# A change to a kernel

A Trainium2 kernel in raw Bass for eight cores. Each change is traced through the code before it is run; then its result is given, and at the end why.

## The inputs

From the reference program:

~~~python
D_MODEL = 1024
BATCH = 32
SEQ = 2048
DEPTH = 1
DEC_BATCH = 32
DEC_SEQ = 16
PAST_LEN = 2048
CHUNK = 64
LRU_WIDTH = D_MODEL // 2
ATTN_WIDTH = D_MODEL - LRU_WIDTH
HEAD_DIM = 64
N_HEADS = ATTN_WIDTH // HEAD_DIM
N_LRU_BLOCKS = 8
LRU_BLOCK = LRU_WIDTH // N_LRU_BLOCKS
CONV_WIDTH = 4
LRU_C = 8.0
LEFT_CHUNKS = 8
BAND = (LEFT_CHUNKS + 1) * CHUNK
MAX_REL = 128
D_FF = ((8 * D_MODEL // 3 + 255) // 256) * 256
IN_COLS = 2 * LRU_WIDTH + 3 * ATTN_WIDTH
EPS = 1e-6
CACHE_ROWS = min(LEFT_CHUNKS * CHUNK, PAST_LEN)
def setup_inputs(seed: int = 0) -> dict:
    key = jax.random.key(seed)
    ks = jax.random.split(key, 24)
    f32 = jnp.float32
    def nrm(k, shape, s):
        return s * jax.random.normal(k, shape, f32)
    u = jax.random.uniform(ks[14], (DEPTH, LRU_WIDTH), f32, 0.9, 0.999)
    s = u ** (1.0 / LRU_C)
    lam = jnp.log(s) - jnp.log1p(-s)
    return {
        'x_prompt': nrm(ks[0], (BATCH, SEQ, D_MODEL), 1.0),
        'x_sample': nrm(ks[1], (DEC_BATCH, DEC_SEQ, D_MODEL), 1.0),
        'state_conv': nrm(ks[2], (DEPTH, DEC_BATCH, CONV_WIDTH - 1, LRU_WIDTH), 1.0),
        'state_lru': nrm(ks[3], (DEPTH, DEC_BATCH, LRU_WIDTH), 0.5),
        'cache_k': nrm(ks[4], (DEPTH, DEC_BATCH, CACHE_ROWS, N_HEADS, HEAD_DIM), 1.0),
        'cache_v': nrm(ks[5], (DEPTH, DEC_BATCH, CACHE_ROWS, N_HEADS, HEAD_DIM), 1.0),
        'norm_mix': 1.0 + nrm(ks[6], (DEPTH, D_MODEL), 0.05),
        'w_in': nrm(ks[7], (DEPTH, D_MODEL, IN_COLS), D_MODEL ** -0.5),
        'conv_w': nrm(ks[8], (DEPTH, CONV_WIDTH, LRU_WIDTH), CONV_WIDTH ** -0.5),
        'conv_b': nrm(ks[9], (DEPTH, LRU_WIDTH), 0.02),
        'lru_wa': nrm(ks[10], (DEPTH, N_LRU_BLOCKS, LRU_BLOCK, LRU_BLOCK), LRU_BLOCK ** -0.5),
        'lru_ba': nrm(ks[11], (DEPTH, LRU_WIDTH), 0.02),
        'lru_wx': nrm(ks[12], (DEPTH, N_LRU_BLOCKS, LRU_BLOCK, LRU_BLOCK), LRU_BLOCK ** -0.5),
        'lru_bx': nrm(ks[13], (DEPTH, LRU_WIDTH), 0.02),
        'lru_lambda': lam,
        'rel_bias': nrm(ks[15], (DEPTH, N_HEADS, 2 * MAX_REL + 1), 0.1),
        'norm_lru_out': 1.0 + nrm(ks[16], (DEPTH, LRU_WIDTH), 0.05),
        'norm_attn_out': 1.0 + nrm(ks[17], (DEPTH, ATTN_WIDTH), 0.05),
        'w_out': nrm(ks[18], (DEPTH, D_MODEL, D_MODEL), D_MODEL ** -0.5),
        'norm_ffn': 1.0 + nrm(ks[19], (DEPTH, D_MODEL), 0.05),
        'w_gate': nrm(ks[20], (DEPTH, D_MODEL, D_FF), D_MODEL ** -0.5),
        'w_up': nrm(ks[21], (DEPTH, D_MODEL, D_FF), D_MODEL ** -0.5),
        'w_down': nrm(ks[22], (DEPTH, D_FF, D_MODEL), D_FF ** -0.5),
        'norm_final': 1.0 + nrm(ks[23], (D_MODEL,), 0.05),
    }
~~~

## The kernel

This version passes the check below. Parts that the changes do not touch are left out, as marked.

~~~python
import numpy as np
from contextlib import ExitStack
import concourse.bass as bass
import concourse.mybir as mybir
from concourse.bass_utils import run_bass_kernel_spmd
F32 = mybir.dt.float32
BF16 = mybir.dt.bfloat16
AF = mybir.ActivationFunctionType
ALU = mybir.AluOpType
D = 1024
LW = 512
DFF = 2816
NF = 22
INC = 2560
EPS = 1e-6
NEG = -30000.0
NCD = dict(allow_slow_non_contiguous=True)
C0 = 0.7978845608028654
C1 = 0.7978845608028654 * 0.044715
B_IN = [0, 1, 2, 3]
B_INV = 4
B_INK = 5
B_OUT = [6, 7]
B_GU = list(range(8, 19))
B_DN = list(range(19, 25))
NBLK = 25
NFW = 5
NMW = 5
NSLOTS = 66
NCAST = 14
SS1, R1, SS2, R2, SS3, R3, SSA, SL0, RL, SCA = (0, 4, 8, 12, 16, 20, 24, 28, 32, 36)
T1C, T2C, T3C, TAC, TLC, RS, SQL = (40, 44, 48, 52, 56, 60, 68)
IN_ORDER = {"p": [0, 1, 4, 5, 2, 3, 6, 7, 8, 9, 10, 11, 12, 13, 14, 15],
            "s": [8, 9, 10, 11, 12, 13, 14, 15, 0, 1, 4, 5, 2, 3, 6, 7]}
def tiles_of(NSEQ, SEQ, NS, DSEQ):
    NT = SEQ // 512
    tiles = []
    for s in range(NSEQ):
        for t in range(NT):
            tiles.append(dict(kind="p", s=s, t=t, nb=4, nr=128, ntok=512, nseg=1, L=512, last=(t == NT - 1),
                              row0=s * SEQ + t * 512, woff=(t % 2) * 512, vblk=[(4 * t + b) % 8 for b in range(4)]))
    tiles.append(dict(kind="s", s=0, t=0, nb=1, nr=NS * DSEQ, ntok=NS * DSEQ, nseg=NS, L=DSEQ, last=True, row0=0,
                      woff=512, vblk=[4]))
    return tiles
def casts_of(late_k):
    gu = [(g, i) for i in range(NF // 2) for g in "gu"]
    order = [("in", i) for i in (0, 2, 1, 3, 4, 5, 6, 7)] + [("v", 0), ("v", 1)] + [("out", i) for i in range(4)]
    ks, dn = [("k", 0), ("k", 1)], [("dn", half, i) for half in range(2) for i in range(6)]
    return order + (gu + dn + ks if late_k else gu[:16] + ks + gu[16:] + dn)
def cast_slots(n):
    at = [(0, -1)] * NCAST + [(0, s) for s in range(15, NSLOTS, 3)]
    return at + [(1, 2 * i) for i in range(n - len(at))]
def units_of(T, NS):
# ... lines 54 to 59 left out
    else:
        for sq in range(NS):
            for hg in range(2):
                out += [(sq, hg, cb, sq == 0 and cb == 0, False) for cb in range(4)]
        out += [(NS, hg, 4, False, True) for hg in range(2)]
    return out
def rounds_of(T, NS):
    us = units_of(T, NS)
    if T["kind"] == "s":
        return [[i, i + 1] for i in range(0, len(us), 2)] + [[]]
    out = []
    for i, (m, hg, kb, fst, lst) in enumerate(us):
        if fst or len(out[-1]) == 3:
            out.append([])
        out[-1].append(i)
    return out + [[]]
def plan_of(T, NS):
    plan = [[] for _ in range(NSLOTS)]
    def put(s, *step):
        plan[s].append(step)
# ... lines 80 to 130 left out
    if prompt:
        for i in range(len(rounds_of(T, NS))):
            first = [step for step in plan[34 + i] if step[0] in ("v", "o")]
            plan[34 + i] = first + [("att", i)] + [step for step in plan[34 + i] if step[0] not in ("v", "o")]
    return plan
def build(NSEQ, SEQ, NS, DSEQ=16):
    nc = bass.Bass("TRN2", target_bir_lowering=False)
    dt = lambda n, s, k="ExternalInput", d=F32: nc.dram_tensor(n, s, d, kind=k).ap()
    xp = dt("x_prompt", [NSEQ * SEQ, D])
    xs = dt("x_sample", [NS * DSEQ, D])
    state_conv = dt("state_conv", [NS, 3, LW])
# ... lines 142 to 162 left out
    O = "ExternalOutput"
# ... lines 164 to 175 left out
    tiles = tiles_of(NSEQ, SEQ, NS, DSEQ)
    J = len(tiles)
    BLK, UN, GRP, KV, LAST = [0], [0], [0], [0], [0]
# ... lines 179 to 184 left out
    GW = [8 * sum(T["last"] * T["nseg"] for T in tiles[:j]) for j in range(J + 1)]
# ... lines 186 to 189 left out
    def chunk(j, s):
        return ("gu"[s % 2], s // 2) if s < 2 * NF else ("d", (s - 2 * NF) // 11, (s - 2 * NF) % 11)
    fturn, mturn, mpos, xturn, fn, mn, mlast = {}, {}, {}, {}, [0] * 4, [0] * 3, 0
    f_loads, m_loads, now = [], [], 0
    def take_f(key, bank):
        fturn[key] = (bank, fn[bank])
        fn[bank] += 1
    def take_m(key, nbank):
        nonlocal mlast
        mlast = (mlast + 1) % nbank
        mturn[key] = (mlast, mn[mlast])
        mpos[key] = now
        mn[mlast] += 1
    xload_at = {}
    for p in range(J + 2):
        for s in range(NSLOTS):
            now += 1
            if p >= 2 and s < tiles[p - 2]["nb"]:
                xturn["n3", p - 2, s] = len(xturn)
            if p < J and 5 <= s < 5 + tiles[p]["nb"]:
                xload_at[p, s - 5] = now
            if 1 <= p <= J:
                j, ck = p - 1, chunk(p - 1, s)
# ... lines 213 to 218 left out
                        for b in range(tiles[j]["nb"]):
# ... lines 220 to 224 left out
            for step in mix(p, s):
# ... lines 226 to 234 left out
                        take_m(("s", p, i), nbank)
                if kind in ("sq1", "sq2"):
                    xturn["t" + kind[2], p, a[0]] = len(xturn)
                if kind == "ckx":
                    xturn["ck", p, a[0], a[1]] = len(xturn)
                if kind == "in" and a[0] % 2 == 0:
                    m_loads.append([(p, "in", a[0] // 2), ("in", p, a[0] + 1)])
                if kind in ("v", "k") and a[0] == 0:
                    for half in range(2):
                        m_loads.append([(p, kind, half), (kind, p, tiles[p]["nb"] - 1)])
                if kind == "o" and a == (0, 0):
                    for half in range(4):
                        m_loads.append([(p, "out", half), ("o", p, tiles[p]["nb"] - 1, 1)])
    xorder = list(xturn)
    casts = casts_of(SEQ >= 1536)
    cast_no = {key: i for i, key in enumerate(casts)}
    cast_at = cast_slots(len(casts))
    castpos = lambda key: NSLOTS * cast_at[cast_no[key]][0] + cast_at[cast_no[key]][1] + 9
    fslot = {l[0]: i for i, l in enumerate(f_loads)}
    mslot = {l[0]: i for i, l in enumerate(m_loads)}
    order = [(max(f_loads[i - NFW][2] if i >= NFW else 0, castpos(f_loads[i][0][1:]) if f_loads[i][0][0] == 0 else 0), 1,
              i, ("f", i)) for i in range(len(f_loads))]
    order += [(mpos[m_loads[i - NMW][1]] if i >= NMW else 0, 0, i, ("m", i)) for i in range(len(m_loads))]
    slot0 = xload_at[J - 1, 0] - 5
    order += [(slot0 + 5, -2, 0, ("state",))]
    for sq in range(NS):
        for half in range(2):
            order += [(slot0 + (28 + 7 * (sq - 1) + half if sq else 10), 2, half, ("ck", sq, half)),
                      (slot0 + (31 + 7 * (sq - 1) + half if sq else 10), 3, half, ("cv", sq, half))]
    order = [o[3] for o in sorted(order, key=lambda o: o[:3])]
    with ExitStack() as es:
        sb = lambda n, s, d=F32: es.enter_context(nc.sbuf_tensor(n, s, d))
        sem = lambda n: es.enter_context(nc.semaphore(n))
        fw = sb("fw", [128, NFW, 2048], BF16)
        mw = sb("mw", [128, NMW, 2048], BF16)
        X = sb("X", [128, 2, 4, D])
        actT = sb("actT", [128, 8, 512], BF16)
        ffnT = sb("ffnT", [128, 8, 512], BF16)
        hT = sb("hT", [128, NF, 512], BF16)
        tmp = sb("tmp", [128, 2, 4, 512])
        upre = sb("upre", [128, 4, 515])
        gbuf = sb("gbuf", [128, 4, 512])
        qT = sb("qT", [128, 8, 512], BF16)
        kT = sb("kT", [128, 4, 1024], BF16)
        vext = sb("vext", [128, 8, 8, 66], BF16)
        ucb = sb("ucb", [128, 2, 512], BF16)
        y2 = sb("y2", [128, 2, 512], BF16)
# ... lines 282 to 289 left out
        gfin = sb("gfin", [128, D])
        gw = sb("gw", [128, 2, 4, 128], BF16)
        ident = sb("ident", [128, 128], BF16)
        turned = sb("turned", [128, 128], BF16)
        ones = sb("ones", [128, 2], BF16)
        cst = sb("cst", [128, 64])
        st = sb("st", [128, 96])
        hprev = sb("hprev", [128, 4, 4])
        tails = sb("tails", [128, 2, 32])
        rowsT = sb("rowsT", [128, 2, 32])
        gains = sb("gains", [128, 3, 8])
        pp = lambda n: es.enter_context(nc.psum_tensor(n, [128, 512], F32))
        psF = [pp("psF%d" % i) for i in range(4)]
        psM = [pp("psM%d" % i) for i in range(3)]
        psO = pp("psO")
        CW = lambda j, c: cst[:, j * 4 + c: j * 4 + c + 1]
        CB = lambda c: cst[:, 16 + c: 17 + c]
        HBA = lambda c: cst[:, 20 + c: 21 + c]
        HBX = lambda c: cst[:, 24 + c: 25 + c]
        C8 = lambda c: cst[:, 28 + c: 29 + c]
        HC8 = lambda c: cst[:, 32 + c: 33 + c]
        EM05 = cst[:, 40:41]
        EP05 = cst[:, 41:42]
        s_x0, s_x = [sem("x0%d" % b) for b in range(4)], [sem("x%d" % b) for b in range(4)]
        s_ext, s_bias, s_gfin, g_mask, d_ident = sem("ext"), sem("bias"), sem("gfin"), sem("g_mask"), sem("d_ident")
        s_cast = [sem("cast%d" % i) for i in range(NCAST)]
        w_in_r = w_in.rearrange("(k p) c -> p k c", p=128)
        w_out_r = w_out.rearrange("(k p) c -> p k c", p=128)
        w_gu_r = {"g": w_gate.rearrange("(k p) c -> p k c", p=128), "u": w_up.rearrange("(k p) c -> p k c", p=128)}
        w_d_r = w_down.rearrange("(k p) c -> p k c", p=128)
        def scratch(key):
            kind, *i = key
            if kind == "dn":
                w = 2048 if i[1] < 5 else 1024
                return wsc[B_DN[i[1]]][:, i[0] * w:(i[0] + 1) * w]
            blk = {"in": B_IN[i[0] // 2 % 4], "v": B_INV, "k": B_INK, "out": B_OUT[i[0] // 2 % 2], "g": B_GU[i[0] % 11],
                   "u": B_GU[i[0] % 11]}[kind]
            h = {"g": 0, "u": 1}.get(kind, i[0] % 2)
            return wsc[blk][:, h * 2048:(h + 1) * 2048]
        def original(key):
            kind, *i = key
            if kind == "dn":
                return w_d_r[:, 4 * i[1]:min(4 * i[1] + 4, NF), i[0] * 512:(i[0] + 1) * 512]
            if kind in "gu":
                return w_gu_r[kind][:, :, i[0] * 256:(i[0] + 1) * 256]
            if kind == "in":
                return w_in_r[:, :, i[0] * 256:(i[0] + 1) * 256]
            if kind == "out":
                return w_out_r[:, 2 * i[0]:2 * i[0] + 2, :]
            c0 = 2048 if kind == "v" else 1536
            return w_in_r[:, 4 * i[0]:4 * i[0] + 4, c0:c0 + 512]
        def cast(g, n):
            if n >= NCAST:
                g.wait_ge(s_cast[n % NCAST], 16 * (n // NCAST))
            w = original(casts[n])
            g.dma_start(out=scratch(casts[n]).rearrange("p (k c) -> p k c", k=w.shape[1]), in_=w).then_inc(s_cast[n % NCAST], 16)
# ... lines 346 to 348 left out
        E8 = scr[0:8, 1, :]
        u_rows, u_misc, u_e8, u_cols, u_cst, u_gains = (sem("u_" + n) for n in ("rows", "misc", "e8", "cols", "cst", "gains"))
        u_clr, u_gst, u_id, u_half, u_lam, u_ext = (sem("u_" + n) for n in ("clr", "gst", "id", "half", "lam", "ext"))
        vectors = [(conv_w.rearrange("j (c p) -> (j c) p", p=128), 0)]
        vectors += [(w.rearrange("(c p) -> c p", p=128), r) for w, r in
                    [(conv_b, 16), (lru_ba, 20), (lru_bx, 24), (lru_lambda, 28),
                     (norm_mix, 32), (norm_ffn, 40), (norm_lru_out, 48), (norm_attn_out, 52)]]
        def setup_sync(sp):
            for w, r in vectors[5:]:
                if r == 32:
                    sp.wait_ge(u_clr, 1)
                sp.dma_start(out=rows[r:r + w.shape[0], :], in_=w).then_inc(u_rows, 16)
            for b in range(4):
                sp.dma_start(out=X[:, 0, b, :], in_=xp[b * 128:(b + 1) * 128, :]).then_inc(s_x0[b], 16)
            sp.wait_ge(u_ext, 2)
            sp.dma_start(out=ext, in_=E8[:, 0:400]).then_inc(s_ext, 16)
        def setup_gpsimd(g):
            for n in range(4):
# ... lines 367 to 427 left out
        block = es.enter_context(nc.Block())
        s_f = [sem("f%d" % i) for i in range(NFW)]
        s_m = [sem("m%d" % i) for i in range(NMW)]
        s_y = [sem("y%d" % b) for b in range(4)]
        s_k, s_v, s_state, s_tail = sem("k"), sem("v"), sem("state"), sem("tail")
        s_ck, s_cv = [sem("ck%d" % h) for h in range(2)], [sem("cv%d" % h) for h in range(2)]
        f_filled = [sem("f_filled%d" % i) for i in range(4)]
        f_taken = [sem("f_taken%d" % i) for i in range(4)]
        m_filled = [sem("m_filled%d" % i) for i in range(3)]
        m_taken = [sem("m_taken%d" % i) for i in range(3)]
        p_pv, p_dn = sem("p_pv"), sem("p_dn")
        a_sq1, a_ucb, a_gsq, a_e1, a_e2, a_tg, a_sqrt, a_sqA, a_sq2, a_tanh, a_sq3, a_cv = (
            sem("a_" + n) for n in ("sq1", "ucb", "gsq", "e1", "e2", "tg", "sqrt", "sqA", "sq2", "tanh", "sq3", "cv"))
        d_xs1, d_cv, d_iu, d_gl, d_b, d_scan, d_yl, d_rc, d_fin, d_ssl, d_yab, d_xs2, d_y, d_ck, d_tail, d_st = (
            sem("d_" + n) for n in ("xs1", "conv", "iu", "gl", "b", "scan", "yl", "rc", "fin", "ssl", "yab", "xs2", "y", "ck", "tail", "st"))
        g_t1, g_r1, g_hist, g_g1, g_g2, g_hp, g_y2, g_rl, g_sql, g_ta, g_sa, g_sca, g_t2, g_r2, g_t3, g_r3, g_z, g_w, g_si, g_yl, g_xs1 = (
            sem("g_" + n) for n in ("t1", "r1", "hist", "g1", "g2", "hp", "y2", "rl", "sql", "ta", "sa", "sca", "t2",
                                    "r2", "t3", "r3", "z", "w", "si", "yl", "xs1"))
        uv = lambda T, c: upre[:, c, 0:T["nseg"] * (3 + T["L"])].rearrange("p (s l) -> p s l", s=T["nseg"])
# ... lines 447 to 450 left out
        V = lambda T, c, k: tmp[:, c % 2, k - 1, 0:T["ntok"]]
        yv = lambda c: gbuf[:, c, :].bitcast(BF16)[:, 0:512]
        def kvst(T, which, b):
            if which == "k":
                return ya[0:T["nr"], b, :]
            return upre[0:T["nr"], b, 3:515] if T["kind"] == "p" else ya[0:T["nr"], 3, :]
# ... lines 457 to 459 left out
        CV = lambda sg: 12 * (sg % 2)
        HV = lambda sg: 24 + 4 * (sg % 2)
        def tail_views(conv, lru, nseg):
            out = []
            for kb in range((nseg + 1) // 2):
                n = min(2, nseg - 2 * kb)
                cr = conv[2 * kb:2 * kb + n].rearrange("s j (c p) -> (s j c) p", p=128)
                hr = lru[2 * kb:2 * kb + n].rearrange("s (c p) -> (s c) p", p=128)
                for g in range(4):
                    out.append((cr[:, 32 * g:32 * g + 32], rowsT[32 * g:32 * g + 12 * n, kb, :]))
                    out.append((hr[:, 32 * g:32 * g + 32], rowsT[32 * g + 24:32 * g + 24 + 4 * n, kb, :]))
            return out
        def wait_filled(e, key):
            e.wait_ge(m_filled[mturn[key][0]], mturn[key][1] + 1)
        def wait_taken(e, key):
            e.wait_ge(m_taken[mturn[key][0]], mturn[key][1] + 1)
        def wait_ffilled(e, key):
            e.wait_ge(f_filled[fturn[key][0]], fturn[key][1] + 1)
        def wait_ftaken(e, key):
            e.wait_ge(f_taken[fturn[key][0]], fturn[key][1] + 1)
        def wait_xsb(e, key):
            i = xturn[key] - 2
            if i >= 0:
                old = xorder[i]
                if old[0] == "n3":
                    e.wait_ge(a_sq3, BLK[old[1]] + old[2] + 1)
                else:
                    wait_filled(e, old)
        @block.tensor
        def _(pe):
            pe.wait_ge(d_ident, 1)
            def free(key):
                if mturn[key][1]:
                    pe.wait_ge(m_taken[mturn[key][0]], mturn[key][1])
                return mturn[key][0]
            def f_free(key):
                if fturn[key][1]:
                    pe.wait_ge(f_taken[fturn[key][0]], fturn[key][1])
                return fturn[key][0]
            def f_loaded(*blk):
                pe.wait_ge(s_f[fslot[blk] % NFW], 16 * (fslot[blk] // NFW + 1))
            def m_loaded(*blk):
                pe.wait_ge(s_m[mslot[blk] % NMW], 16 * (mslot[blk] // NMW + 1))
            def transposes(key, signal, at, nr):
                pe.wait_ge(signal, at)
                t = free(key)
                q = xturn[key] % 2
                for k in range(8):
                    i = pe.transpose(out=bf8(t)[:, k, 0:nr], in_=xsb[0:nr, q, k * 128:(k + 1) * 128],
                                     identity=ident[0:nr, 0:nr])
                i.then_inc(m_filled[t], 1)
            def feed_forward(j, s):
                T = tiles[j]
# ... lines 513 to 526 left out
                else:
# ... lines 528 to 534 left out
                    for b in range(nb):
# ... lines 536 to 541 left out
                        if c == 10:
                            i.then_inc(f_filled[t], 1)
                        elif b == nb - 1 and c % 2:
                            i.then_inc(p_dn, 1)
            def project(p, T, m):
                TS = slice(0, T["ntok"])
                if m == (8 if T["kind"] == "s" else 0):
                    for b in range(T["nb"]):
                        wait_taken(pe, ("t1", p, b))
                if m % 2 == 0:
                    m_loaded(p, "in", m // 2)
                wv = mw[:, mslot[p, "in", m // 2] % NMW, :].rearrange("p (k a c) -> p a k c", k=8, a=2)
                t = free(("in", p, m))
                for k in range(8):
                    i = pe.matmul(psM[t][:, TS], lhsT=wv[:, m % 2, k, :], rhs=actT[:, k, TS], start=(k == 0), stop=(k == 7))
                i.then_inc(m_filled[t], 1)
            def rows(p, T, which, b):
                nr = T["nr"]
                if b == 0:
                    m_loaded(p, which, 0)
                    m_loaded(p, which, 1)
                t = free((which, p, b))
                for k in range(8):
                    wv = mw[:, mslot[p, which, k // 4] % NMW, :].rearrange("p (k c) -> p k c", k=4)
                    i = pe.matmul(psM[t][0:nr, :], lhsT=actT[:, k, b * 128:b * 128 + nr], rhs=wv[:, k % 4, :],
                                  start=(k == 0), stop=(k == 7))
                i.then_inc(m_filled[t], 1)
            def gates(p, T, c):
                TS = slice(0, T["ntok"])
                pe.wait_ge(a_ucb, 4 * p + c + 1)
                for i in range(2):
                    t = free(("ga", p, c, i))
                    pe.matmul(psM[t][:, TS], lhsT=gw[:, i, c, :], rhs=ucb[:, c % 2, TS], start=True,
                              stop=True).then_inc(m_filled[t], 1)
            def squares(p, T, pr):
                nr = T["nr"]
                pe.wait_ge(g_y2, 4 * p + 2 * pr + 2)
                t = free(("ssl", p, pr))
                for b in range(T["nb"]):
                    for q in range(2):
                        i = pe.matmul(psM[t][0:nr, b:b + 1], lhsT=y2[:, q, b * 128:b * 128 + nr], rhs=ones[:, 0:1],
                                      start=(q == 0), stop=(q == 1), skip_group_check=True)
                i.then_inc(m_filled[t], 1)
            def scores(p, T, u):
# ... lines 586 to 598 left out
                for pair in range(2):
                    hp = hg * 2 + pair
                    i = pe.matmul(sv[0:nk, 2 * pair:2 * pair + 2, 0:ncol], lhsT=kT[:, hp, kcol:kcol + nk],
                                  rhs=qT[:, 2 * hp:2 * hp + 2, qs], start=(pair == 0), stop=(bias is None and pair == 1),
                                  skip_group_check=True)
                if bias is not None:
# ... lines 605 to 607 left out
            def values(p, T, u):
# ... lines 609 to 624 left out
                ov = o[:, 0:260].rearrange("p (h d) -> p h d", h=4)
                pu = pT0[:] if T["kind"] == "p" and kb == 0 else pT[:, (UN[p] + u) % 4, :]
                for jj in range(4):
                    i = pe.matmul(ov[0:w, jj, :], lhsT=pu[0:nk, jj * w:(jj + 1) * w],
                                  rhs=vext[0:nk, vb, hg * 4 + jj, 0:65], start=(fst and jj == 0), stop=(lst and jj == 3),
                                  skip_group_check=True)
                i.then_inc(p_pv, 1)
            def attention(p, T, i):
# ... lines 633 to 640 left out
                for u in rounds[p][i]:
                    if T["kind"] == "s" and u % 8 == 0 and u < 8 * NS:
                        for half in range(2):
                            wait_taken(pe, ("ck", p, u // 8, half))
                    scores(p, T, u)
            def y_transposes(p, T, b):
                nr = T["nr"]
                pe.wait_ge(d_yab, BLK[p] + b + 1)
                t = free(("tA", p, b))
                for hp in range(4):
                    i = pe.transpose(out=bf8(t)[:, hp, 0:nr], in_=yab[0:nr, b % 2, hp * 128:(hp + 1) * 128],
                                     identity=ident[0:nr, 0:nr])
                i.then_inc(m_filled[t], 1)
            def out(p, T, b, half):
                nr = T["nr"]
                if b == 0 and half == 0:
                    pe.wait_ge(g_yl, 4 * p + 4)
                    for i in range(4):
# ... lines 659 to 669 left out
            for p in range(J + 1):
                for s in range(NSLOTS):
                    if p:
                        feed_forward(p - 1, s)
                    for kind, *a in mix(p, s):
                        T = tiles[p]
# ... lines 676 to 693 left out
                        elif kind == "t2":
                            transposes(("t2", p, a[0]), d_xs2, BLK[p] + a[0] + 1, T["nr"])
        @block.scalar
        def _(a):
            setup_scalar(a)
            def feed_forward(j, s):
                ck, TS = chunk(j, s), slice(0, tiles[j]["ntok"])
                if ck[0] == "g":
                    f = ck[1]
                    wait_ffilled(a, ("g", j, f))
                    if NF * j + f >= 2:
                        wait_ftaken(a, ("u", j, f - 2) if f >= 2 else ("u", j - 1, NF + f - 2))
                    a.activation(out=scr[:, f % 2, TS], in_=psF[fbank(("g", j, f))][:, TS], func=AF.Tanh,
                                 scale=0.5).then_inc(a_tanh, 1)
            def square3(j, b):
                nr, q = tiles[j]["nr"], xturn["n3", j, b] % 2
                for half in range(2):
                    wait_ftaken(a, ("d", j, half, b))
                wait_xsb(a, ("n3", j, b))
                a.activation(out=xsb[0:nr, q, :], in_=X[0:nr, j % 2, b, :], func=AF.Square,
                             accum_out=st[0:nr, SS3 + b:SS3 + b + 1]).then_inc(a_sq3, 1)
            def square1(p, T, b):
                nr, q = T["nr"], xturn["t1", p, b] % 2
                if p:
                    a.wait_ge(s_x[b], 16 * p)
                else:
                    a.wait_ge(s_x0[b], 16)
                wait_xsb(a, ("t1", p, b))
                a.activation(out=xsb[0:nr, q, :], in_=X[0:nr, p % 2, b, :], func=AF.Square,
                             accum_out=st[0:nr, SS1 + b:SS1 + b + 1]).then_inc(a_sq1, 1)
            def project(p, T, m):
                TS, c, t = slice(0, T["ntok"]), m % 4, bank(("in", p, m))
                wait_filled(a, ("in", p, m))
                if m < 4:
                    if p:
                        a.wait_ge(g_hist, 4 * (p - 1) + c + 1)
                    if LAST[p]:
                        a.wait_ge(s_v, 16 * KV[p])
                    a.activation(out=uv(T, c)[:, :, 3:3 + T["L"]], in_=seg(T, psM[t][:, TS]),
                                 func=AF.Copy).then_inc(m_taken[t], 1)
                elif m < 8:
                    if p:
                        wait_filled(a, ("o", p - 1, tiles[p - 1]["nb"] - 1, 1))
                    a.activation(out=gbuf[:, c, TS], in_=psM[t][:, TS], func=AF.Copy).then_inc(m_taken[t], 1)
                elif m < 12:
                    a.activation(out=qT[0:64, 2 * c, TS], in_=psM[t][0:64, TS], func=AF.Copy)
                    a.activation(out=qT[64:128, 2 * c + 1, TS], in_=psM[t][64:128, TS],
                                 func=AF.Copy).then_inc(m_taken[t], 1)
                else:
                    a.activation(out=kT[:, c, T["woff"]:T["woff"] + T["ntok"]], in_=psM[t][:, TS],
# ... lines 744 to 758 left out
            def conv_copy(p, T, c):
                TS = slice(0, T["ntok"])
                a.wait_ge(d_cv, 16 * p + 4 * c + 4)
                if c >= 2:
                    wait_filled(a, ("ga", p, c - 2, 1))
                a.activation(out=ucb[:, c % 2, TS], in_=V(T, c, 4), func=AF.Copy).then_inc(a_ucb, 1)
            def gelu_square(p, T, c):
                TS = slice(0, T["ntok"])
                wait_taken(a, ("in", p, 4 + c))
                if 4 * p + c - 1 > 0:
                    a.wait_ge(d_b, 4 * p + c - 1)
                a.activation(out=V(T, c, 1), in_=gbuf[:, c, TS], func=AF.Square).then_inc(a_gsq, 1)
            def gelu_tanh(p, T, c):
                a.wait_ge(g_g2, 4 * p + c + 1)
                a.activation(out=V(T, c, 1), in_=V(T, c, 1), func=AF.Tanh).then_inc(a_tg, 1)
            def gates(p, T, c):
                TS = slice(0, T["ntok"])
# ... lines 776 to 789 left out
            def root(p, T, c):
                a.wait_ge(a_e2, 4 * p + c + 1)
                a.activation(out=V(T, c, 1), in_=V(T, c, 1), func=AF.Sqrt, bias=0.25, scale=-0.25).then_inc(a_sqrt, 1)
            def cached_keys(p, sq, half):
                t = bank(("ck", p, sq, half))
                wait_filled(a, ("ck", p, sq, half))
                for cbl in range(2):
                    c0 = (2 * half + cbl) * 128
                    i = a.activation(out=kT[:, :, c0:c0 + 128], in_=bf8(t)[:, cbl * 4:cbl * 4 + 4, :], func=AF.Copy)
                i.then_inc(m_taken[t], 1)
            def cached_values(p, sq, half):
                a.wait_ge(s_cv[half], 16 * (sq + 1))
                a.wait_ge(p_pv, UN[p] + 8 * sq)
                for cb in range(2):
                    a.activation(out=vext[:, 2 * half + cb, :, 0:64],
                                 in_=cstV(half)[:, cb, :].rearrange("p (h d) -> p h d", h=8), func=AF.Copy).then_inc(a_cv, 1)
# ... lines 806 to 830 left out
            def square_y(p, T, b):
                nr = T["nr"]
                a.wait_ge(d_fin, GRP[p] + 2 * b + 2)
                if BLK[p] + b >= 1:
                    a.wait_ge(a_sqA, BLK[p] + b)
                a.activation(out=yab[0:nr, b % 2, :], in_=ya[0:nr, b, :], func=AF.Square,
                             accum_out=st[0:nr, SSA + b:SSA + b + 1]).then_inc(a_sqA, 1)
            def square2(p, T, b):
                nr, q = T["nr"], xturn["t2", p, b] % 2
                for half in range(2):
                    wait_taken(a, ("o", p, b, half))
                wait_xsb(a, ("t2", p, b))
                a.activation(out=xsb[0:nr, q, :], in_=X[0:nr, p % 2, b, :], func=AF.Square,
                             accum_out=st[0:nr, SS2 + b:SS2 + b + 1]).then_inc(a_sq2, 1)
            for p in range(J + 2):
                for s in range(NSLOTS):
                    if p >= 2 and s < tiles[p - 2]["nb"]:
                        square3(p - 2, s)
                    if 1 <= p <= J:
                        feed_forward(p - 1, s)
                    for kind, *x in mix(p, s):
                        T = tiles[p]
# ... lines 853 to 880 left out
        def _(v):
            setup_vector(v)
            def feed_forward(j, s):
                T, ck, TS = tiles[j], chunk(j, s), slice(0, tiles[j]["ntok"])
                nb, nr = T["nb"], T["nr"]
                if ck[0] == "u":
# ... lines 887 to 893 left out
                    v.scalar_tensor_tensor(out=hT[:, f, TS], in0=s0, scalar=0.5, in1=psF[tu][:, TS], op0=ALU.mult,
                                           op1=ALU.mult).then_inc(f_taken[tu], 1)
                elif ck[0] == "d" and ck[2] == 10:
                    half = ck[1]
                    for b in range(nb):
# ... lines 899 to 902 left out
            def final(j, b):
                nr = tiles[j]["nr"]
                v.wait_ge(s_gfin, 16)
                v.wait_ge(g_r3, BLK[j] + b + 1)
                v.scalar_tensor_tensor(out=X[0:nr, j % 2, b, :], in0=X[0:nr, j % 2, b, :], scalar=st[0:nr, R3 + b:R3 + b + 1],
                                       in1=gfin[0:nr, :], op0=ALU.mult, op1=ALU.mult).then_inc(d_y, 1)
            def scale(key, rcol, ready, at, done, par, nr, b):
                v.wait_ge(ready, at)
                v.tensor_scalar(out=xsb[0:nr, xturn[key] % 2, :], in0=X[0:nr, par, b, :],
                                scalar1=st[0:nr, rcol + b:rcol + b + 1], scalar2=None, op0=ALU.mult).then_inc(done, 1)
            def gained(key, dst, gain, nr, b):
                t = bank(key)
                wait_filled(v, key)
                n = gain.shape[1]
                v.tensor_tensor(out=dst[:, :, b * 128:b * 128 + nr], in0=bf8(t)[:, 0:n, 0:nr],
                                in1=gain.unsqueeze(2).to_broadcast([128, n, nr]),
                                op=ALU.mult).then_inc(m_taken[t], 1)
            def conv(p, T, c):
                L = T["L"]
# ... lines 922 to 935 left out
            def gelu(p, T, c):
                TS = slice(0, T["ntok"])
                v.wait_ge(a_tg, 4 * p + c + 1)
                v.scalar_tensor_tensor(out=gbuf[:, c, TS], in0=V(T, c, 1), scalar=1.0, in1=gbuf[:, c, TS], op0=ALU.add,
                                       op1=ALU.mult).then_inc(d_gl, 1)
            def gate(p, T, c):
                wait_taken(v, ("ga", p, c, 1))
                v.wait_ge(d_cv, 16 * p + 4 * c + 4)
                v.scalar_tensor_tensor(out=V(T, c, 2), in0=V(T, c, 2), scalar=1.0, in1=V(T, c, 4), op0=ALU.add,
                                       op1=ALU.mult).then_inc(d_iu, 1)
            def scan(p, T, c):
                TS = slice(0, T["ntok"])
# ... lines 948 to 962 left out
            def tail(p, T):
                v.wait_ge(g_w, GW[p + 1])
                if LAST[p]:
                    v.wait_ge(s_tail, 16 * 8 * LAST[p])
                v.transpose(out=rowsT[:], in_=tails[:]).then_inc(d_tail, 1)
            def state():
                v.wait_ge(s_state, 16 * 8 * ((NS + 1) // 2))
                v.transpose(out=tails[:], in_=rowsT[:]).then_inc(d_st, 1)
            def sum_squares(p, T, pr):
                nb, nr, t = T["nb"], T["nr"], bank(("ssl", p, pr))
                wait_filled(v, ("ssl", p, pr))
                if pr == 0:
                    v.tensor_scalar(out=st[0:nr, SL0:SL0 + nb], in0=psM[t][0:nr, 0:nb], scalar1=1.0 / LW, scalar2=EPS,
                                    op0=ALU.mult, op1=ALU.add).then_inc(m_taken[t], 1)
                else:
                    wait_taken(v, ("ssl", p, 0))
                    v.scalar_tensor_tensor(out=st[0:nr, TLC:TLC + nb], in0=psM[t][0:nr, 0:nb], scalar=1.0 / LW,
                                           in1=st[0:nr, SL0:SL0 + nb], op0=ALU.mult, op1=ALU.add).then_inc(m_taken[t], 1)
# ... lines 981 to 996 left out
            def scale_y(p, T, b):
                nr = T["nr"]
                v.wait_ge(g_sca, BLK[p] + b + 1)
                if b >= 2:
                    wait_filled(v, ("tA", p, b - 2))
                v.tensor_scalar(out=yab[0:nr, b % 2, :], in0=ya[0:nr, b, :], scalar1=st[0:nr, SCA + b:SCA + b + 1],
                                scalar2=None, op0=ALU.mult).then_inc(d_yab, 1)
            def residual(p, T, b, half):
                nr, t = T["nr"], bank(("o", p, b, half))
                xh = X[0:nr, p % 2, b, half * 512:(half + 1) * 512]
                wait_filled(v, ("o", p, b, half))
                v.scalar_tensor_tensor(out=xh, in0=psM[t][0:nr, :], scalar=st[0:nr, RL + b:RL + b + 1], in1=xh,
                                       op0=ALU.mult, op1=ALU.add).then_inc(m_taken[t], 1)
            def cached_keys(p, sq, half):
                q = xturn["ck", p, sq, half] % 2
                v.wait_ge(s_ck[half], 16 * (sq + 1))
                wait_xsb(v, ("ck", p, sq, half))
                v.tensor_copy(out=xsb[:, q, :].rearrange("p (cb f) -> p cb f", cb=2), in_=cstK(half)).then_inc(d_ck, 1)
            for p in range(J + 2):
                for s in range(NSLOTS):
# ... lines 1017 to 1019 left out
                    if 1 <= p <= J:
                        feed_forward(p - 1, s)
                    if p >= 2 and 1 <= s <= tiles[p - 2]["nb"]:
                        final(p - 2, s - 1)
                    for kind, *x in mix(p, s):
                        T = tiles[p]
# ... lines 1026 to 1035 left out
                        elif kind == "ssl":
                            sum_squares(p, T, x[0])
                        elif kind == "tail" and T["last"]:
                            tail(p, T)
                        elif kind == "state":
                            state()
                        elif kind == "ckx":
                            cached_keys(p, x[0], x[1])
                        elif kind == "att" and x[0]:
                            for u in rounds[p][x[0] - 1]:
                                finish(p, T, u)
# ... lines 1047 to 1051 left out
                            residual(p, T, x[0], x[1])
                        elif kind == "xs2":
                            scale(("t2", p, x[0]), R2, g_r2, BLK[p] + x[0] + 1, d_xs2, p % 2, T["nr"], x[0])
                        elif kind == "t2":
                            if p and x[0] == 0:
                                wait_ffilled(v, ("u", p - 1, NF - 1))
                            gained(("t2", p, x[0]), ffnT, gains[:, 1, :], T["nr"], x[0])
        @block.gpsimd
        def _(g):
            setup_gpsimd(g)
            def rsqrt(nr, ss, tc, rc, ready, at, mid, done):
                g.wait_ge(ready, at)
                g.tensor_scalar(out=st[0:nr, tc:tc + 1], in0=st[0:nr, ss:ss + 1], scalar1=1.0 / D, scalar2=EPS, op0=ALU.mult,
                                op1=ALU.add).then_inc(mid, 1)
                g.wait_ge(mid, at)
                g.tensor_tensor(out=st[0:nr, rc:rc + 1], in0=st[0:nr, tc:tc + 1], in1=EM05[0:nr, :], op=ALU.pow).then_inc(done, 1)
            def store(j, b):
                T = tiles[j]
                nr, r0 = T["nr"], T["row0"] + b * 128
                g.wait_ge(d_y, BLK[j] + b + 1)
                g.dma_start(out=(y_prompt if T["kind"] == "p" else y_sample)[r0:r0 + nr, :],
                            in_=X[0:nr, j % 2, b, :]).then_inc(s_y[b], 16)
            def load_x(p, T, b):
                if p >= 2:
                    g.wait_ge(s_y[b], 16 * (p - 1))
                r0 = T["row0"] + b * 128
                g.dma_start(out=X[0:T["nr"], p % 2, b, :], in_=(xp if T["kind"] == "p" else xs)[r0:r0 + T["nr"], :]
                            ).then_inc(s_x[b], 16)
            def history(p, T, c):
                if T["last"]:
                    wait_taken(g, ("in", p, c))
                    if c == 0 and LAST[p]:
                        g.wait_ge(d_tail, LAST[p])
                    if T["kind"] == "s":
                        g.wait_ge(g_si, 3 * ((NS + 1) // 2))
                    for sg in range(T["nseg"]):
                        g.tensor_copy(out=tails[:, sg // 2, CV(sg):CV(sg) + 12].rearrange("p (j c) -> p j c", c=4)[:, :, c],
                                      in_=uv(T, c)[:, sg, T["L"]:T["L"] + 3]).then_inc(g_w, 1)
                if T["kind"] == "p":
                    g.wait_ge(d_cv, 16 * p + 4 * c + 4)
                    if T["last"]:
                        g.memset(upre[:, c, 0:3], 0.0).then_inc(g_hist, 1)
                    else:
                        g.tensor_copy(out=upre[:, c, 0:3], in_=upre[:, c, 512:515]).then_inc(g_hist, 1)
            def rows(p, T, which, b):
                if T["last"]:
                    wait_taken(g, (which, p, b))
                    if T["kind"] == "p":
                        dst = (prompt_v if which == "v" else prompt_k)[T["s"]][b * 128:(b + 1) * 128, :]
                    else:
                        dst = (sample_v if which == "v" else sample_k)[:, :]
                    g.dma_start(out=dst, in_=kvst(T, which, b)).then_inc(s_k if which == "k" else s_v, 16)
            def gelu_poly(p, T, c):
                V1 = V(T, c, 1)
                g.wait_ge(a_gsq, 4 * p + c + 1)
                g.tensor_scalar(out=V1, in0=V1, scalar1=C1, scalar2=C0, op0=ALU.mult, op1=ALU.add).then_inc(g_g1, 1)
                g.wait_ge(g_g1, 4 * p + c + 1)
                g.tensor_tensor(out=V1, in0=V1, in1=gbuf[:, c, 0:T["ntok"]], op=ALU.mult).then_inc(g_g2, 1)
# ... lines 1110 to 1129 left out
            def lru_scale(p, T):
                nb, nr = T["nb"], T["nr"]
                wait_taken(g, ("ssl", p, 1))
                g.tensor_tensor(out=st[0:nr, RL:RL + nb], in0=st[0:nr, TLC:TLC + nb],
                                in1=EM05[0:nr, :].to_broadcast([nr, nb]), op=ALU.pow).then_inc(g_rl, 1)
                g.tensor_tensor(out=st[0:nr, SQL:SQL + nb], in0=st[0:nr, TLC:TLC + nb],
                                in1=EP05[0:nr, :].to_broadcast([nr, nb]), op=ALU.pow).then_inc(g_sql, 1)
            def attention_scale(p, T, b):
                nr, n = T["nr"], BLK[p] + b + 1
                g.wait_ge(a_sqA, n)
                g.tensor_scalar(out=st[0:nr, TAC + b:TAC + b + 1], in0=st[0:nr, SSA + b:SSA + b + 1], scalar1=1.0 / LW,
                                scalar2=EPS, op0=ALU.mult, op1=ALU.add).then_inc(g_ta, 1)
                g.wait_ge(g_ta, n)
                g.tensor_tensor(out=st[0:nr, SCA + b:SCA + b + 1], in0=st[0:nr, TAC + b:TAC + b + 1], in1=EM05[0:nr, :],
                                op=ALU.pow).then_inc(g_sa, 1)
                g.wait_ge(g_sa, n)
                g.wait_ge(g_sql, p + 1)
                g.tensor_tensor(out=st[0:nr, SCA + b:SCA + b + 1], in0=st[0:nr, SCA + b:SCA + b + 1],
                                in1=st[0:nr, SQL + b:SQL + b + 1], op=ALU.mult).then_inc(g_sca, 1)
            def tail(p, T):
                g.wait_ge(d_tail, LAST[p] + 1)
                conv, lru = (prompt_conv, prompt_lru) if T["kind"] == "p" else (sample_conv, sample_lru)
                s0 = T["s"] if T["kind"] == "p" else 0
                for dst, src in tail_views(conv[s0:s0 + T["nseg"]], lru[s0:s0 + T["nseg"]], T["nseg"]):
                    g.dma_start(out=dst, in_=src).then_inc(s_tail, 16)
            def state(p):
                g.wait_ge(d_st, 1)
                g.wait_ge(g_hist, 4 * p)
                g.wait_ge(g_hp, 4 * p)
                g.wait_ge(s_v, 16 * KV[p])
                for kb in range((NS + 1) // 2):
                    for s2 in range(2):
                        sg = 2 * kb + s2
                        g.tensor_copy(out=upre[:, :, sg * 19:sg * 19 + 3],
                                      in_=tails[:, kb, CV(sg):CV(sg) + 12].rearrange("p (j c) -> p c j", c=4)).then_inc(g_si, 1)
                    g.tensor_copy(out=hprev[:, :, 2 * kb:2 * kb + 2],
                                  in_=tails[:, kb, 24:32].rearrange("p (s c) -> p c s", s=2)).then_inc(g_si, 1)
            def clear(p, u):
                U = UN[p] + u
                g.wait_ge(p_pv, U - 3)
                g.memset(pT[:, U % 4, 0:256], 0.0).then_inc(g_z, 1)
            def bias_tables():
                g.wait_ge(s_ext, 16)
                for i, base in enumerate([129, 1]):
                    g.dma_start(out=biasT[:, i, :, :],
                                in_=bass.AP(tensor=ext.tensor, offset=base, ap=[[1, 128], [400, 8], [1, 128]])).then_inc(s_bias, 16)
                for s in range(4):
                    g.dma_start(out=biasN[16 * s:16 * s + 16, :, 48 - 16 * s:64 - 16 * s],
                                in_=bass.AP(tensor=ext.tensor, offset=113, ap=[[1, 16], [400, 8], [1, 16]])).then_inc(s_bias, 16)
            for p in range(J + 2):
                for s in range(NSLOTS):
                    if (p, s) == (0, 14):
                        bias_tables()
                    if (p, s) == (0, 33):
                        g.wait_ge(s_bias, 16 * 6)
                        g.memset(biasT[0:64, 1, :, 0:64], NEG).then_inc(g_mask, 1)
                    if (p, s) in cast_at:
                        cast(g, cast_at.index((p, s)))
                    if p >= 2 and s < tiles[p - 2]["nb"]:
                        n = BLK[p - 2] + s + 1
                        rsqrt(tiles[p - 2]["nr"], SS3 + s, T3C + s, R3 + s, a_sq3, n, g_t3, g_r3)
                    if p >= 2 and 1 <= s <= tiles[p - 2]["nb"]:
                        store(p - 2, s - 1)
                    if 1 <= p < J and 5 <= s < 5 + tiles[p]["nb"]:
                        load_x(p, tiles[p], s - 5)
                    for kind, *x in mix(p, s):
                        T = tiles[p]
                        if kind == "sq1":
                            rsqrt(T["nr"], SS1 + x[0], T1C + x[0], R1 + x[0], a_sq1, BLK[p] + x[0] + 1, g_t1, g_r1)
                            g.wait_ge(g_r1, BLK[p] + x[0] + 1)
                            g.tensor_scalar(out=xsb[0:T["nr"], xturn["t1", p, x[0]] % 2, :], in0=X[0:T["nr"], p % 2, x[0], :],
                                            scalar1=st[0:T["nr"], R1 + x[0]:R1 + x[0] + 1], scalar2=None,
                                            op0=ALU.mult).then_inc(g_xs1, 1)
                        elif kind == "conv":
                            history(p, T, x[0])
                        elif kind in ("v", "k"):
                            rows(p, T, kind, x[0])
                        elif kind == "gelA":
                            gelu_poly(p, T, x[0])
                        elif kind == "scan":
                            after_scan(p, T, x[0])
                        elif kind == "rl":
                            lru_scale(p, T)
                        elif kind == "att" and T["kind"] == "s":
                            for u in rounds[p][x[0]]:
                                if units[p][u][0] < NS:
                                    clear(p, u)
                        elif kind == "tail" and T["last"]:
                            tail(p, T)
                        elif kind == "state":
# ... lines 1220 to 1224 left out
            for b in range(4):
                g.wait_ge(s_y[b], 16 * (J if b == 0 else J - 1))
            g.wait_ge(s_tail, 16 * 8 * (LAST[J - 1] + (NS + 1) // 2))
            g.wait_ge(s_k, 16 * KV[J])
            g.wait_ge(s_v, 16 * KV[J])
        @block.sync
        def _(sp):
            setup_sync(sp)
            for what, *x in order:
                if what == "f":
                    (j, kind, *at), _, _ = f_loads[x[0]]
                    if x[0] >= NFW:
                        last = f_loads[x[0] - NFW][1]
                        if isinstance(last, int):
                            sp.wait_ge(p_dn, last)
                        else:
                            wait_ffilled(sp, last)
                    w = scratch((kind, *at))
                    if j == 0:
                        sp.wait_ge(s_cast[cast_no[kind, *at] % NCAST], 16 * (cast_no[kind, *at] // NCAST + 1))
                    sp.dma_start(out=fw[:, x[0] % NFW, 0:w.shape[1]], in_=w).then_inc(s_f[x[0] % NFW], 16)
                elif what == "m":
                    (p, kind, i), _ = m_loads[x[0]]
                    if x[0] >= NMW:
                        wait_filled(sp, m_loads[x[0] - NMW][1])
                    if p == min(q for q in range(J) if (q, kind, i) in mslot):
                        sp.wait_ge(s_cast[cast_no[kind, i] % NCAST], 16 * (cast_no[kind, i] // NCAST + 1))
                    sp.dma_start(out=mw[:, x[0] % NMW, :], in_=scratch((kind, i))).then_inc(s_m[x[0] % NMW], 16)
                elif what == "state":
                    sp.wait_ge(s_tail, 16 * 8 * LAST[J - 1])
                    sp.wait_ge(d_tail, LAST[J - 1])
                    for src, dst in tail_views(state_conv, state_lru, NS):
                        sp.dma_start(out=dst, in_=src).then_inc(s_state, 16)
                elif what == "ck":
                    sq, half = x
                    if sq:
                        sp.wait_ge(d_ck, 2 * (sq - 1) + half + 1)
                    elif J >= 3:
                        sp.wait_ge(s_y[1 + half], 16 * (J - 2))
                    sp.dma_start(out=cstK(half), in_=cache_k[sq][half * 256:(half + 1) * 256, :].rearrange("(c p) f -> p c f", p=128)
                                 ).then_inc(s_ck[half], 16)
                elif what == "cv":
                    sq, half = x
                    if sq:
                        sp.wait_ge(a_cv, 4 * (sq - 1) + 2 * half + 2)
                    elif half == 0 and J >= 3:
                        sp.wait_ge(s_y[3], 16 * (J - 2))
                    elif half == 1:
                        sp.wait_ge(d_yab, BLK[J - 1])
                    sp.dma_start(out=cstV(half), in_=cache_v[sq][half * 256:(half + 1) * 256, :].rearrange("(c p) f -> p c f", p=128)
                                 ).then_inc(s_cv[half], 16)
    return nc
_CACHE = {}
def kernel(**inputs):
    NC = 8
    B, SEQ, _ = inputs["x_prompt"].shape
    DB, DSEQ, _ = inputs["x_sample"].shape
    NSEQ = B // NC
    NS = DB // NC
# ... lines 1284 to 1304 left out
    R = res.results
# ... lines 1306 to 1318 left out
~~~

## The check

Each version is built for the chip and then run in the instruction-level simulator with its race detector on. The run must end, and the outputs must be finite and agree with the reference within bounds. A version can fail by a data race, a semaphore race, a deadlock, NaN or inf, wrong values, a read of memory that it has not written, or a refusal by the build. The simulator fills memory that was never written with NaN and refuses most reads of bytes that still belong to an earlier tile. The race detector takes semaphore waits and drains, with what follows from them, as order. Queue order serves between TensorE's matmuls and transposes, except in the row-tile case below; on another engine it does not order a compute instruction's write after an earlier compute instruction's read, whatever the distance. It also counts as data races, when nothing orders them, two engines on one PSUM bank and 32-partition quadrant, reads included; two matmuls from different row tiles of one tiling mode into one bank and quadrant; and two Pool instructions in which different Q7 cores both read or both write the same 16 partitions, the cores being counted from each operand's start partition. A wait on an engine's compute instruction covers its earlier compute instructions. Most reads of SBUF or PSUM bytes last written under another tensor's name are refused, padding included.

## Change 1, to the kernel above

~~~diff
--- before.py
+++ after.py
@@ -255,6 +255,7 @@
     order = [(max(f_loads[i - NFW][2] if i >= NFW else 0, castpos(f_loads[i][0][1:]) if f_loads[i][0][0] == 0 else 0), 1,
               i, ("f", i)) for i in range(len(f_loads))]
     order += [(mpos[m_loads[i - NMW][1]] if i >= NMW else 0, 0, i, ("m", i)) for i in range(len(m_loads))]
+    order += [(0, -1, b, ("x", b)) for b in range(tiles[1]["nb"])]
     slot0 = xload_at[J - 1, 0] - 5
     order += [(slot0 + 5, -2, 0, ("state",))]
     for sq in range(NS):
@@ -714,10 +715,10 @@
                              accum_out=st[0:nr, SS3 + b:SS3 + b + 1]).then_inc(a_sq3, 1)
             def square1(p, T, b):
                 nr, q = T["nr"], xturn["t1", p, b] % 2
-                if p:
-                    a.wait_ge(s_x[b], 16 * p)
+                if p >= 2:
+                    a.wait_ge(s_x[b], 16 * (p - 1))
                 else:
-                    a.wait_ge(s_x0[b], 16)
+                    a.wait_ge(s_x0[b], 16 * (p + 1))
                 wait_xsb(a, ("t1", p, b))
                 a.activation(out=xsb[0:nr, q, :], in_=X[0:nr, p % 2, b, :], func=AF.Square,
                              accum_out=st[0:nr, SS1 + b:SS1 + b + 1]).then_inc(a_sq1, 1)
@@ -1072,8 +1073,7 @@
                 g.dma_start(out=(y_prompt if T["kind"] == "p" else y_sample)[r0:r0 + nr, :],
                             in_=X[0:nr, j % 2, b, :]).then_inc(s_y[b], 16)
             def load_x(p, T, b):
-                if p >= 2:
-                    g.wait_ge(s_y[b], 16 * (p - 1))
+                g.wait_ge(s_y[b], 16 * (p - 1))
                 r0 = T["row0"] + b * 128
                 g.dma_start(out=X[0:T["nr"], p % 2, b, :], in_=(xp if T["kind"] == "p" else xs)[r0:r0 + T["nr"], :]
                             ).then_inc(s_x[b], 16)
@@ -1190,7 +1190,7 @@
                         rsqrt(tiles[p - 2]["nr"], SS3 + s, T3C + s, R3 + s, a_sq3, n, g_t3, g_r3)
                     if p >= 2 and 1 <= s <= tiles[p - 2]["nb"]:
                         store(p - 2, s - 1)
-                    if 1 <= p < J and 5 <= s < 5 + tiles[p]["nb"]:
+                    if 2 <= p < J and 5 <= s < 5 + tiles[p]["nb"]:
                         load_x(p, tiles[p], s - 5)
                     for kind, *x in mix(p, s):
                         T = tiles[p]
@@ -1250,6 +1250,9 @@
                     if p == min(q for q in range(J) if (q, kind, i) in mslot):
                         sp.wait_ge(s_cast[cast_no[kind, i] % NCAST], 16 * (cast_no[kind, i] // NCAST + 1))
                     sp.dma_start(out=mw[:, x[0] % NMW, :], in_=scratch((kind, i))).then_inc(s_m[x[0] % NMW], 16)
+                elif what == "x":
+                    b, r0 = x[0], tiles[1]["row0"] + x[0] * 128
+                    sp.dma_start(out=X[:, 1, b, :], in_=xp[r0:r0 + 128, :]).then_inc(s_x0[b], 16)
                 elif what == "state":
                     sp.wait_ge(s_tail, 16 * 8 * LAST[J - 1])
                     sp.wait_ge(d_tail, LAST[J - 1])
~~~

### Trace

1. The hunks, in the diff's order.
 - `order` gains `(0, -1, b, ("x", b))` for each block of tile 1, so four new entries on the sync queue.
 - `square1` on ScalarE: tiles p >= 2 wait `s_x[b]` at `16 * (p - 1)`; tiles 0 and 1 wait `s_x0[b]` at `16 * (p + 1)`.
 - `load_x` on Pool drops its `if p >= 2`, keeping the `s_y[b]` wait at `16 * (p - 1)`.
 - The Pool loop calls `load_x` for `2 <= p < J` instead of `1 <= p < J`.
 - The sync loop gets an `"x"` branch: a DMA into `X[:, 1, b, :]` that adds 16 to `s_x0[b]`.

2. Shapes first. BATCH 32 over 8 cores gives NSEQ = 4, and SEQ 2048 gives NT = 4, so J = 17 and NS = 4. `tiles[1]` is prompt, s = 0, t = 1, nb = 4, nr = 128, row0 = 512. The new source rows for b = 0..3 are 512..639, 640..767, 768..895 and 896..1023 of `xp`, which is what `load_x` with p = 1 would have read. The destination `X[:, 1, b, :]` is parity 1 with 1024 F32 columns, matching the source [128, 1024]. A plain F32 DMA from the sync engine is legal, and the last dimension is contiguous.

3. Do the counts on `s_x` still fit? The loads at p = 2, 3, ..., 16 add 16 each to block 0. The wait at p = 2 is 16, at p = 3 it is 32, at p = 9 it is 128, and at p = 16 it is 16 * 15 = 240. Load number p - 1 is the one for tile p, so each wait names its own tile's load. The sample tile p = 16 has nb = 1 and uses only block 0. These totals agree.

4. Are successive loads on one `s_x[b]` kept apart? `load_x` at p = 3 waits `s_y[b]` at 32, so the store of tile 1 has landed. That store needs `d_y`, which needs `g_r3`, which needs `a_sq3` of tile 1. ScalarE ran `square1` for tile 2, in pass p = 2, and the question is whether that precedes. `square3(1, b)` runs in pass p = 3 of the ScalarE loop, after pass 2 ended, and its wait follows `square1(2, b)` in program order. So the wait at 16 on `s_x[b]` was passed before the p = 3 load is issued. The chain through `g.wait_ge(s_y[b], 16 * (p - 1))` closes this.

5. The first `load_x`, p = 2, writes `X[:, 0, b, :]` and waits `s_y[b] >= 16`, the store of tile 0. The dropped `if` guarded only p = 1, which no longer calls the function. No wait is lost.

6. Now where does the new DMA stand in the sync queue? `order` is sorted by the first three fields. The "m" loads with i < 5 have key (0, 0, i). The "f" loads of tile 0 have a first field of at least `castpos`, which is no less than 8. "state" and the cache loads start at `slot0 + 5` or later. So the four "x" entries, key (0, -1, b), come first in b order, straight after `setup_sync`.

7. The sync queue therefore issues, in order, the rows loads, then
 `sp.dma_start(out=X[:, 0, b, :], ...).then_inc(s_x0[b], 16)` for b = 0..3, then `sp.wait_ge(u_ext, 2)`, then the `ext` store, then
 `sp.dma_start(out=X[:, 1, b, :], ...).then_inc(s_x0[b], 16)` for b = 0..3. The "x" branch holds no wait of its own. The only wait between the two increments of one `s_x0[b]` is `u_ext` at 2.

8. Does `u_ext >= 2` imply that the first load of block b has landed, or that ScalarE has passed its wait on it? `u_ext` belongs to the setup of `E8`, the bias table in `scr[0:8, 1, :]`; the instructions that raise it are in the left-out setup lines. ScalarE's `s_x0` wait stands in `square1`, after `setup_scalar(a)` in its queue. The value sync waits for is set while the bias rows are prepared. Nothing printed in that path takes `s_x0`: the printed wait on it is in `square1` only, and no printed line sends `square1`'s progress back to the sync queue before the "x" entries. The setup lines are left out, so a wait on `s_x0` there cannot be excluded, but the bias table needs no data from `X`.

9. What the shared semaphore means with numbers, block 0. Tile 0's wait is `a.wait_ge(s_x0[0], 16 * (p + 1))` with p = 0, so 16. Two DMAs of +16 can be in flight: the load of `X[:, 0, 0, :]` and the load of `X[:, 1, 0, :]`. The Trainium skill's DMA page ("Why a DMA increments its semaphore by 16 and not by 1") says that a DMA's 16 arrives as separate +1 writes by engines that finish independently, and that with two DMAs in flight on one semaphore the wait for the first can pass before the first has fully landed, filled by early completions of the second. Its section on HWDGE ordering adds that completion is not FIFO per issuing engine. So the wait at 16 can be met by increments of either load.

10. Could order on the one sync queue rescue it? By the page just cited it does not order completion. The kernel elsewhere keeps one DMA outstanding per semaphore where a partial count is waited for: `cast` issues `g.wait_ge(s_cast[n % NCAST], 16 * (n // NCAST))` before reusing a semaphore on its own queue, and an "m" load with index at least NMW waits `wait_filled` of the user of the old contents, which itself waited on `s_m`. `s_bias` shares one semaphore across six DMAs but is waited for only at the total, 16 * 6. The `s_x0` wait of tile 0 is a partial count, 16 of 32, and has neither safeguard.

11. Tile 1's wait at 32 is the full total of `s_x0[b]`, so it covers both loads. That one is sound; the fault lies with tile 0's wait alone.

12. Remaining places. The early fill of `X[:, 1, ...]`: its readers at tile 1 wait 32, and its next writer is the p = 3 load, behind `s_y` at 32. Whether setup uses that half of `X` as scratch (lines 282 to 289 and 346 to 348 are left out) is not visible, and the verdict does not rest on it. The cache staging waits on `s_y` counts, which the stores still produce unchanged. No cycle appears: the "x" DMAs wait for nothing, so the "m" loads behind them are not held up.

13. Weighing. The counts and addresses are right, and values would come out right whenever the first loads land before the second ones finish. The fault is tile 0's wait at 16 on `s_x0[b]`, which two unordered DMA completions can both feed, and it is present whatever the schedule unless an unseen setup line orders them. The same gap would leave ScalarE's read of `X[:, 0, b, :]` unordered with its load, but that follows from the ambiguous wait, so a semaphore race is the expected first report.

Verdict before the run: it fails with a semaphore race (chance of passing: 8 in 100).

### Result

The version failed with a semaphore race.

~~~text
SemaphoreRace: Activation (I-23263) waits for semaphore $100 x00 >= 16, which can be met by SP (I-38008) (incremented it to 16) and also by SP (I-38014) (incremented it to 32): on hardware the wait may pass after either.
~~~

## Trying a fix

Steps 8 to 10 found it: Activation's `x00 >= 16` is `square1` for tile 0, block 0; SP's increment to 16 is the setup load, to 32 the "x" DMA. A repair must order each block's second load after its first; waiting on sync keeps both counts.

~~~diff
--- before.py
+++ after.py
@@ -1253,4 +1253,5 @@
                 elif what == "x":
                     b, r0 = x[0], tiles[1]["row0"] + x[0] * 128
+                    sp.wait_ge(s_x0[b], 16)
                     sp.dma_start(out=X[:, 1, b, :], in_=xp[r0:r0 + 128, :]).then_inc(s_x0[b], 16)
                 elif what == "state":
~~~

Each "x" DMA now starts only after the 16 increments of its block's first load, so its own come after all that tile 0's wait counts. The setup loads wait for nothing new, so no cycle arises, and tile 1 still waits for 32. The remaining risk is a left-out setup line that uses `X[:, 1, ...]` as scratch, which the early load could overwrite and the first fault could have hidden. Chance of passing: 85 in 100.

The patched version passed the check.

The pass confirms that SP's wait orders block b's second load after the increments that tile 0's wait counts; the patched version was not run on a chip. It cures the fault and keeps the early loads, but gives up the overlap of a block's two loads and holds the sync entries behind them. No race with setup scratch, the forecast's guess at left-out lines, was reported.

"A repair must order each block's second load after its first" is false: a separate count would also serve. For instance, tile 1 could use a semaphore of its own, waited for at 16.

## Why change 1 failed

A wait for 16 identifies one DMA only if no other DMA on that semaphore can raise it before those 16 have arrived. The rule comes from the message and from the DMA page. Before the change, `s_x0[b]` received one load only; tile 1 used `s_x[b]`.

A chip could be harmed: the skill reports stale reads when two DMAs in flight share a semaphore, so ScalarE could square rows of `X` not yet landed (not run).

The trace in hindsight. The forecast before the first run was right, by the right cause. Steps 7 to 9 decided it.

Step 13 is false in "values would come out right whenever the first loads land before the second ones finish". By step 9, a second load still unfinished can supply part of the 16, for example 1 beside 15 of the first, so the wait passes before the first has landed.

Step 10 is too wide in "keeps one DMA outstanding per semaphore where a partial count is waited for". `tail` sends eight DMAs on `s_tail` for a prompt sequence, and the wait at `16 * 8 * LAST[p]` is below the run's total. It is safe because the next eight are issued only after the `d_tail` that follows that wait.

Step 12 is false in "its next writer is the p = 3 load": `residual` and `final` write tile 1's `X[:, 1, b, :]` before that load. The verdict does not rest on these sentences.

Step 8 left open an ordering wait in the left-out setup lines; the first result shows that none orders the pair. The patched version supplies one in the "x" branch.

To carry over. When a second DMA is moved onto a semaphore that already counts another, check that, before the second DMA is issued, every wait for less than the total has passed or the increments it counts have all arrived; issue order on one queue does not give that.
